# A change to a kernel

A Trainium2 kernel in raw Bass for eight cores. Each change is traced through the code before it is run; then its result is given, and at the end why.

## The inputs

From the reference program:

~~~python
D_MODEL = 1024
BATCH = 1
SEQ = 512
DEPTH = 1
CHUNK = 64
ATT_HEADS = 16
ATT_KV_HEADS = 2
ATT_HEAD_DIM = 64
ATT_GROUP = ATT_HEADS // ATT_KV_HEADS
WINDOW = 128
WINDOW_CHUNKS = WINDOW // CHUNK
ATT_Q_W = ATT_HEADS * ATT_HEAD_DIM
ATT_KV_W = ATT_KV_HEADS * ATT_HEAD_DIM
DN_HEADS = 8
DN_KEY_DIM = 128
DN_VAL_DIM = 128
DN_QK_W = DN_HEADS * DN_KEY_DIM
DN_V_W = DN_HEADS * DN_VAL_DIM
CONV_K = 4
CONV_W = 2 * DN_QK_W + DN_V_W
N_BRANCHES = 2
IN_SPLITS = (ATT_Q_W, ATT_KV_W, ATT_KV_W, CONV_W, DN_HEADS, DN_HEADS, DN_V_W, N_BRANCHES * D_MODEL)
IN_COLS = sum(IN_SPLITS)
D_FF = 4 * D_MODEL
EPS = 1e-6
NEG_BIG = -1e30
kernel_name = "hybrid_swa_sink_gated_deltanet_block"
_drawn_inputs = setup_inputs
def setup_inputs(seed: int = 0) -> dict:
    key = jax.random.key(seed)
    ks = jax.random.split(key, 16)
    f32 = jnp.float32
    def normal(k, shape, scale):
        return jax.random.normal(k, shape, f32) * scale
    x = normal(ks[0], (BATCH, SEQ, D_MODEL), 1.0)
    norm_mix_w = 1.0 + normal(ks[1], (DEPTH, D_MODEL), 0.02)
    w_in = normal(ks[2], (DEPTH, D_MODEL, IN_COLS), D_MODEL ** -0.5)
    b_gate = normal(ks[3], (DEPTH, N_BRANCHES * D_MODEL), 0.02)
    attn_sinks = normal(ks[4], (DEPTH, ATT_HEADS), 0.5)
    conv_w = normal(ks[5], (DEPTH, CONV_K, CONV_W), CONV_K ** -0.5)
    a_log = jnp.log(jax.random.uniform(ks[6], (DEPTH, DN_HEADS), f32, 1.0, 16.0))
    dt = jnp.exp(jax.random.uniform(ks[7], (DEPTH, DN_HEADS), f32, math.log(1e-3), math.log(1e-1)))
    dt_bias = dt + jnp.log(-jnp.expm1(-dt))
    dn_norm_w = 1.0 + normal(ks[8], (DEPTH, DN_VAL_DIM), 0.02)
    w_branch_attn = normal(ks[9], (DEPTH, ATT_Q_W, D_MODEL), ATT_Q_W ** -0.5)
    w_branch_delta = normal(ks[10], (DEPTH, DN_V_W, D_MODEL), DN_V_W ** -0.5)
    w_out = normal(ks[11], (DEPTH, D_MODEL, D_MODEL), D_MODEL ** -0.5)
    norm_mlp_w = 1.0 + normal(ks[12], (DEPTH, D_MODEL), 0.02)
    w_mlp_up = normal(ks[13], (DEPTH, D_MODEL, D_FF), D_MODEL ** -0.5)
    w_mlp_down = normal(ks[14], (DEPTH, D_FF, D_MODEL), 0.5 * D_FF ** -0.5)
    final_norm_w = 1.0 + normal(ks[15], (D_MODEL,), 0.02)
    return {"x": x, "norm_mix_w": norm_mix_w, "w_in": w_in, "b_gate": b_gate,
            "attn_sinks": attn_sinks, "conv_w": conv_w, "a_log": a_log, "dt_bias": dt_bias,
            "dn_norm_w": dn_norm_w, "w_branch_attn": w_branch_attn,
            "w_branch_delta": w_branch_delta, "w_out": w_out, "norm_mlp_w": norm_mlp_w,
            "w_mlp_up": w_mlp_up, "w_mlp_down": w_mlp_down, "final_norm_w": final_norm_w}
def setup_inputs(seed=0):
    import zlib
    import numpy as np
    out = dict(_drawn_inputs(seed))
    spreads = {}
    factors = {'norm_mix_w': 4.726,
     'b_gate': 8.0,
     'attn_sinks': 8.0,
     'dn_norm_w': 8.0,
     'norm_mlp_w': 18.808,
     'final_norm_w': 8.08}
    for name, (base, spread) in spreads.items():
        noise = np.random.default_rng([zlib.crc32(name.encode()), seed]).standard_normal(out[name].shape)
        drawn = base * np.exp(spread * noise) if base else spread * noise
        out[name] = __import__('jax').numpy.asarray(drawn.astype(out[name].dtype))
    for name, factor in factors.items():
        out[name] = (out[name] * factor).astype(out[name].dtype)
    return out
~~~

## The kernel

This version passes the check below. Parts that the changes do not touch are left out, as marked.

~~~python
import math
from contextlib import ExitStack
import concourse.bass as bass
from concourse import mybir
from concourse.alu_op_type import AluOpType as ALU
F32 = mybir.dt.float32
F32R = mybir.dt.float32r
ACT = mybir.ActivationFunctionType
AX_X = mybir.AxisListType.X
CORES = 8
P = 128
D = 1024
S = 512
KT = D // P
# ... lines 15 to 17 left out
NB = S // P
# ... lines 19 to 35 left out
for _n, _w in (("mix", KT), ("mlp", KT), ("conv", 96), ("alog", NH), ("dtb", NH), ("sinks", 8), ("dnw", 1)):
# ... lines 37 to 39 left out
HEAD = N_PAR + KT * B32
SLOTS = {}
_at = 0
for _n, _w in (("kv", 1), ("aq", 4), ("ga", 4), ("dz", 4), ("gd", 4), ("dq", 4), ("bra", 4), ("brd", 4), ("out", 4),
               ("up0", 4), ("up1", 4), ("up2", 4), ("up3", 4), ("down", 16)):
    SLOTS[_n] = _at
    _at += _w
N_SLOTS = _at
ACC_BANK = {"kv": 3, "aq": 3, "ga": 3, "dz": 3, "gd": 3, "dq": 6, "dq_b": 7, "bra": 0, "brd": 1, "out": 0, "up0": 1,
            "up1": 0, "up2": 1, "up3": 0, "down": 1}
ACCS = list(ACC_BANK)
HALF_BANKS = {"brd": (1, 6), "out": (0, 7)}
K_ORDER = {"brd": range(8), "out": (0, 1, 4, 5, 2, 3, 6, 7), "up0": (0, 1, 4, 5, 2, 3, 6, 7)}
N_ACC_ACT = ACCS.index("bra")
def done(acc):
    acc = acc.removesuffix("_b")
    return SLOTS[acc] + (16 if acc == "down" else 1 if acc == "kv" else 4)
RING_0 = 6
GROW = [(16, (("att", 0), ("arg", 0))),
        (22, (("late_ring", 0), ("raw", 0))),
# ... lines 60 to 67 stand in the diff
N_SMALL = 737
N_KV = 16
RK = 2
MAP = {}
_at = 0
for _n, _w in (("par", N_PAR), ("wbd", KT * B32), ("x", KT * S), ("k", NH * S), ("v", NB * NH * P), ("raw", RK * D), ("vtmp", 2 * S),
               ("own", KT * P), ("sub", 3 * D), ("arg", 2 * D), ("qt", NH * C), ("att", 2 * S + P),
               ("zaq", S), ("const", N_CONST), ("dz", S), ("ga", S), ("gd", S), ("x1", S),
               ("yt", S), ("small", N_SMALL), ("ring", RING_0 * SLOT)):
    MAP[_n] = _at
    _at += _w
ARENA = _at
EARLY = 2 * KT * S + 2 * RK * D
LATE = {}
_at = 0
for _n, _w in (("tt", NB * NH * P), ("dinv", NB * NH * C), ("late_ring", SLOT), ("bias", 3 * S),
# ... lines 84 to 88 left out
def build(nc, x_t, x_own, w_kv, w_own, row_params, consts, scr_g, out):
    with ExitStack() as ctx:
        def sem(name):
            return ctx.enter_context(nc.semaphore(name))
        arena = ctx.enter_context(nc.sbuf_tensor("arena", [P, ARENA], F32))
        with ExitStack() as early:
            h_hi = early.enter_context(nc.sbuf_tensor("h_hi", [P, KT, S], F32R))
            h_lo = early.enter_context(nc.sbuf_tensor("h_lo", [P, KT, S], F32R))
# ... lines 97 to 99 left out
        ps = ctx.enter_context(nc.psum_tensor("ps", [P, 8, 512], F32))
        def flat(name, n, off=0):
            return arena[:, MAP[name] + off:MAP[name] + off + n]
        def grid(name, a, b, off=0):
            return flat(name, a * b, off).rearrange("p (a b) -> p a b", a=a)
        def lflat(name, n, off=0):
            return late[:, LATE[name] + off:LATE[name] + off + n]
        def heads(bank, n=NH):
            return ps[:, bank:bank + 2, :].rearrange("p b (h n) -> p (b h) n", n=P)
        xt = grid("x", KT, S)
        lmat = flat("x", NB * NH * P).rearrange("p (t h n) -> p t h n", t=NB, h=NH)
        kT = grid("k", NH, S)
        vt = flat("v", NB * NH * P).rearrange("p (t h n) -> p t h n", t=NB, h=NH)
        dinv = lflat("dinv", NB * NH * C).rearrange("p (t h n) -> p t h n", t=NB, h=NH)
        raw = grid("raw", RK, D)
        vtmp = grid("vtmp", 2, S)
        l_blk, x_blk, t_blk = (flat("sub", D, D * i).rearrange("p (i j) -> p i j", i=B32) for i in range(3))
        l_diag = flat("sub", D, 2 * D).rearrange("p (q j) -> p q j", q=B32)
        xt_diag = flat("sub", D).rearrange("p (q n) -> p q n", q=B32)
        x_diag = flat("sub", D, 2 * D).rearrange("p (q n) -> p q n", q=B32)
        ST, R, VN = (grid("sub", NH, P, D * i) for i in range(3))
        own = grid("own", KT, P)
        ksq = grid("v", NH, S)
        zq = lflat("zq", D)
        q_tmp, q_sq = zq[:, 0:S], zq[:, S:D]
        g_rows = flat("zaq", P)[0:B32]
        sq_rows = flat("vtmp", S)
        ks_rows = flat("yt", S)
        qT = grid("qt", NH, C)
        at = lflat("at", S).rearrange("p (h n) -> p h n", h=NH)
        zaq, dz, ga, gd, x1, yt = (flat(n, S) for n in ("zaq", "dz", "ga", "gd", "x1", "yt"))
        cst = {n: flat("const", w, o) for n, (o, w) in CONSTS.items()}
        par = {n: flat("par", w, o) for n, (o, w) in PAR.items()}
        conv_w = par["conv"].rearrange("p (b t) -> p b t", t=4)
        wbd = grid("wbd", KT, B32)
        rstd_b = flat("x1", S)
        xsq = grid("v", KT, S)
        tt = lflat("tt", NB * NH * P).rearrange("p (t h n) -> p t h n", t=NB, h=NH)
        bias_a, bias_d, fnw = (lflat("bias", S, S * i) for i in range(3))
        k_dup = flat("att", 256)
        v_tok = flat("att", P, 256)
        k_t2 = flat("att", 256, 384)
        q_s = flat("att", S, 640)
        z_tmp = lflat("z", D)
        tail_of = [lmat[:, 0], lmat[:, 1], lflat("z", D).rearrange("p (h n) -> p h n", h=NH)]
        a_t = flat("k", 4 * S).rearrange("p (j c a n) -> p j c a n", j=4, c=4, a=2)
# ... lines 146 to 148 left out
        def small(n):
            at_small[0] += n
            assert at_small[0] <= N_SMALL
            return flat("small", n, at_small[0] - n)
        ones, eps_c, lnq_c, zero_c = small(P), small(1), small(1), small(1)
        sp_y, sp_t = small(64), small(64)
        sp_y3, sp_t3 = (a.rearrange("p (t n) -> p t n", t=NB) for a in (sp_y, sp_t))
        beta, g, G, g_neg, e_g = (small(32) for _ in range(5))
        ss, ss_e, s_inv, s_col, acol, vcol, tcol, glast = (small(32) for _ in range(8))
        ealog = small(8)
        mx, es, den = small(8), small(8), small(8)
        ego, q_eps, oss, lms = small(4), small(4), small(4), small(4)
        ssx, rsx = small(3), small(2)
        def ring_size(s):
            return RING_0 + sum(len(places) for first, places in GROW if first <= s)
        def ring_place(s):
            if s < RING_0:
                return s
            for first, places in GROW:
                if first <= s < first + len(places):
                    return ring_size(first - 1) + s - first
# ... lines 170 to 180 stand in the diff
            return cst[name][:, 0:w].unsqueeze(1).to_broadcast([P, n, w])
        bd_rows = flat("vtmp", S, S)
        def kv_bank(b):
            return (0, 1, 4, 5)[b] if b < 4 else b % 2
        x_in = [sem(f"x_in{i}") for i in range(4)]
        const_in, rows_in, g_out, e_own_in, out_sent = map(
            sem, ["const_in", "rows_in", "g_out", "e_own_in", "out_sent"])
        e_in = [sem(f"e_in{t}") for t in range(NB)]
        raw_in = [sem(f"raw_in{i}") for i in range(RK)]
        own_in = [sem(f"own_in{i}") for i in range(RING_SIZE)]
        (init_ok, xsq_a, xsq_v, ss_mm, sq_ok, sq_mm, rstd_ok, wbd_ok, hhi_ok, hlo_ok, own_ok, bd_mm, bd_ok, bdt_mm,
         sp_dve, sp_act, g_ok, gc_mm, gr_ok, gc_ok, gexp_ok) = map(sem, [
             "init_ok", "xsq_a", "xsq_v", "ss_mm", "sq_ok", "sq_mm", "rstd_ok", "wbd_ok", "hhi_ok", "hlo_ok",
             "own_ok", "bd_mm", "bd_ok", "bdt_mm", "sp_dve", "sp_act", "g_ok", "gc_mm", "gr_ok", "gc_ok", "gexp_ok"])
        whi_ok, w_ok, kv_mm, normed, tap0_ok, tap, conv_ok, silu_ok, vtr_mm, vt_ok = map(
            sem, ["whi_ok", "w_ok", "kv_mm", "normed", "tap0_ok", "tap", "conv_ok", "silu_ok", "vtr_mm", "vt_ok"])
# ... lines 197 to 203 left out
        (own_mm, acc_a, acc_v, qtr_mm, qtap, qconv_ok, q_ok, qsq_ok, qss_mm, kq_mm,
         at_ok, ks_mm, rt_ok, r_ok, vn_mm, vn_ok, su_mm, s_ok, o_mm, o_dve, oa_ok, oms_ok,
         of_ok, on_ok, y_ok, ytr_mm, yt_ok) = map(sem, [
             "own_mm", "acc_a", "acc_v", "qtr_mm", "qtap", "qconv_ok", "q_ok", "qsq_ok", "qss_mm", "kq_mm",
             "at_ok", "ks_mm", "rt_ok", "r_ok", "vn_mm", "vn_ok", "su_mm", "s_ok",
# ... lines 209 to 220 left out
        def _(sp):
            def load_kv(b):
                if b >= RK:
                    sp.wait_ge(w_ok, b - RK + 1)
                sp.dma_start(raw[:, b % RK, :], w_kv[b]).then_inc(raw_in[b % RK], 16)
            def load_own(*slots):
                for s in slots:
                    grown = [n for n, (first, places) in enumerate(GROW) if first <= s < first + len(places)]
                    if grown == [0]:
                        sp.wait_ge(pv_mm, 1)
                    elif grown == [1]:
                        sp.wait_ge(kv_mm, N_KV)
                    elif grown == [2]:
                        sp.wait_ge(z6_mm, 2)
                    elif grown == [3]:
                        sp.wait_ge(u6_mm, 2)
                    elif grown == [4]:
# ... lines 238 to 252 stand in the diff
                if i == 0:
                    load_kv(0)
            load_kv(1)
            load_kv(2)
            load_own(0)
            load_kv(3)
            load_own(1)
            load_kv(4)
            load_own(2)
            load_kv(5)
            load_own(3, 4)
            load_kv(6)
            load_own(5)
            load_kv(7)
            load_own(6)
            load_kv(8)
            load_own(7)
            load_kv(9)
            load_own(8)
            load_kv(10)
            load_own(9, 10)
            load_kv(11)
            load_own(11)
# ... lines 276 to 290 stand in the diff
        @block.gpsimd
        def _(pool):
            pool.memset(flat("sub", D, D), 0.0).then_inc(xz_ok, 1)
            pool.wait_ge(xz_ok, 1)
            pool.memset(flat("sub", D, D)[:, 0:D:B32 + 1], 1.0).then_inc(xz_ok, 1)
            def lo(b):
                pool.wait_ge(whi_ok, b + 1)
                if b >= RK:
                    pool.wait_ge(kv_mm, b - RK + 1)
                pool.tensor_tensor(w_lo[:, b % RK, :], raw[:, b % RK, :], w_hi[:, b % RK, :].bitcast(F32),
                                   ALU.subtract).then_inc(w_ok, 1)
            pool.wait_ge(x_in[0], 16)
            pool.tensor_tensor(wbd, wbd, cols(par["mix"], KT, B32), ALU.mult).then_inc(wbd_ok, 1)
            pool.wait_ge(w_ok, 2)
            lo(2)
            for i in range(4):
                pool.wait_ge(x_in[i], 16)
            pool.tensor_tensor(own, xt[:, :, S - P:S], cols(par["mix"], KT), ALU.mult).then_inc(own_ok, 1)
            pool.wait_ge(rstd_ok, 1)
            pool.wait_ge(own_ok, 1)
            pool.tensor_tensor(own, own, rstd_b[:, S - P:S].unsqueeze(1).to_broadcast([P, KT, P]), ALU.mult).then_inc(own_ok, 1)
# ... lines 312 to 314 left out
            pool.memset(lflat("tt", NB * NH * P), 0.0).then_inc(tt0_ok, 1)
            pool.memset(lflat("dinv", NB * NH * C)[0:B32], 0.0).then_inc(tt0_ok, 1)
            pool.wait_ge(tt0_ok, 2)
            pool.wait_ge(xd_ok, 2)
            for b in (3, 2, 1, 0):
                rows = slice(B32 * b, B32 * b + B32)
                pool.tensor_copy(tt[rows, :, :, rows].rearrange("p t h i -> p (t h) i"), xt_diag[rows]).then_inc(pl_ok, 1)
                if b < 2:
                    pool.tensor_copy(dinv[rows, :, :, rows].rearrange("p t h j -> p (t h) j"), x_diag[rows]).then_inc(pl_ok, 1)
            pool.wait_ge(rows_in, 32)
# ... lines 325 to 330 left out
            pool.tensor_tensor(q_sq, flat("qt", S), flat("qt", S), ALU.mult).then_inc(qsq_ok, 1)
        @block.tensor
        def _(pe):
            ident = cst["ident"]
            def products(out_ap, lhs, rhs, first, last):
                m = None
                for n, (a, b) in enumerate(((0, 0), (0, 1), (1, 0))):
                    m = pe.matmul(out_ap, lhs[a], rhs[b], start=first and n == 0, stop=last and n == 2)
                return m
            def kv_block(b, k_tiles=range(KT)):
                if k_tiles[0] == 0:
                    pe.wait_ge(w_ok, b + 1)
                    if b >= 4:
                        pe.wait_ge(conv_ok, b - 3 if b < 6 else b - 1)
                for k in k_tiles:
                    if b == 0:
                        pe.wait_ge(hlo_ok, k + 1)
                    w = [h[:, b % RK, P * k:P * k + P] for h in (w_hi, w_lo)]
                    m = products(ps[:, kv_bank(b), :], w, (h_hi[:, k, :], h_lo[:, k, :]), k == 0, k == KT - 1)
                if k_tiles[-1] == KT - 1:
                    m.then_inc(kv_mm, 1)
            def acc_wait(name):
                for prev in reversed(ACCS[:ACCS.index(name)]):
                    if ACC_BANK[prev] == ACC_BANK[name]:
                        n = ACCS.index(prev)
                        pe.wait_ge(*((acc_a, n + 1) if n < N_ACC_ACT else (acc_v, n - N_ACC_ACT + 1)))
                        return
            def own_rows(k):
                return own[:, k, C:P]
# ... lines 360 to 367 stand in the diff
                for i in range(slot0, slot0 + n_slots):
                    w = arrived(SLOTS[name] + i)
                    for kk in range(2):
# ... lines 371 to 377 stand in the diff
            def query_slot(i):
                w = arrived(SLOTS["dq"] + i)
# ... lines 380 to 390 stand in the diff
                    pe.wait_ge(xsq_v, i + 1)
                for k in (2 * i, 2 * i + 1):
                    grp = k % 4
                    ms = pe.matmul(ps[32 * grp:32 * grp + 32, 2, :], ones[:, 0:B32], xsq[:, k, :], start=k < 4, stop=k >= 4)
                if i == 3:
# ... lines 396 to 401 stand in the diff
                kv_block(0, range(2 * i, 2 * i + 2))
            kv_block(1, range(0, 2))
            pe.wait_ge(sq_ok, 1)
            pe.matmul(ps[:, 6, :], ones, sq_rows, start=True, stop=True).then_inc(sq_mm, 1)
            kv_block(1, range(2, KT))
            pe.wait_ge(bd_ok, 1)
            pe.wait_ge(const_in, 16)
            for t in range(NB):
                m = pe.matmul(ps[:, 7, 16 * t:16 * t + 16], bd_rows[:, P * t:P * t + P], cst["sum32"],
                              start=t == 0, stop=True, skip_group_check=True)
            m.then_inc(bdt_mm, 1)
            kv_block(2, range(0, 5))
            pe.wait_ge(g_ok, 1)
            pe.wait_ge(rstd_ok, 1)
            for n, lhs in enumerate((cst["tri"], cst["later"], ones)):
                pe.matmul(ps[:, 6, 32 * n:32 * n + 32], lhs, g, start=n == 0, stop=True, skip_group_check=True)
            pe.matmul(ps[0:B32, 6, P:2 * P], g, cst["tri"], start=False, stop=True, skip_group_check=True)
            pe.matmul(ps[:, 6, 96:104], cst["tri_own"], g[:, 24:32], start=False, stop=True,
                      skip_group_check=True).then_inc(gc_mm, 1)
            kv_block(2, range(5, KT))
            kv_block(3)
            pe.wait_ge(own_ok, 2)
# ... lines 424 to 430 stand in the diff
                pe.wait_ge(silu_ok, 2 * p + 2)
                if p == 0:
                    pe.wait_ge(conv_ok, 4)
                if p == 1:
                    pe.wait_ge(gexp_ok, 5)
                    pe.wait_ge(sp_dve, 2)
                if p == 2:
                    pe.wait_ge(scm_ok, 1)
                if p >= 2:
                    pe.wait_ge(l_ok, p - 1)
                for hh in range(2):
                    for t in range(NB):
                        tok = slice(P * t, P * t + P)
                        m = pe.matmul(heads(4 + 2 * (p % 2))[:, 4 * hh + t, :], kT[:, 2 * p + hh, tok], kT[:, 2 * p + hh, tok],
                                      start=t == 0, stop=True, skip_group_check=True)
                m.then_inc(gram_mm, 1)
# ... lines 447 to 466 left out
            def scores():
                pe.wait_ge(qat_ok, 1)
                pe.wait_ge(l_ok, 1)
                for hl in range(2):
                    rows = slice(64 * hl, 64 * hl + 64)
                    for half in range(2):
                        for cc in range(2):
                            m = pe.matmul(heads(4)[:, 4 * hl + 2 * half + cc, :],
                                          q_s[rows, 256 * half + P * cc:256 * half + P * cc + P],
                                          k_t2[rows, P * half:P * half + P], start=half == 0 and cc == 0, stop=True,
# ... lines 477 to 479 left out
                pe.wait_ge(kat_ok, 2)
                pe.wait_ge(sc_dve, 1)
                for j in range(2):
                    m = pe.transpose(ps[:, 2, P * j:P * j + P], k_dup[:, P * j:P * j + P], ident)
                m.then_inc(kat_mm, 1)
            def queries_t():
                pe.wait_ge(kat_ok, 3)
                for c in range(4):
                    m = pe.transpose(ps[:, 2, P * c:P * c + P], zaq[:, P * c:P * c + P], ident)
                m.then_inc(qat_mm, 1)
            kv_block(4)
            own_slot("aq", 0)
            pe.wait_ge(sq_ok, 1)
            key_square_rows(0)
            kv_block(5)
            key_square_cols(0)
# ... lines 496 to 511 stand in the diff
            key_square_cols(1)
            grams(3)
            own_slot("ga", 1)
            kv_block(9)
            own_slot("ga", 2)
            kv_block(10)
            value_rows(0)
            pe.wait_ge(pn_ok, 1)
            pe.wait_ge(l_ok, 4)
            for a in range(8):
                m = pe.transpose(heads(6)[:, a, :], pr[:, a, :], ident)
            m.then_inc(pt_mm, 1)
            own_slot("ga", 3)
            kv_block(11)
            value_rows(1)
            own_slot("dz", 0)
            pe.wait_ge(pt_ok, 1)
            pe.wait_ge(vt_ok, 2)
            for hl in range(2):
                for half in range(2):
                    m = pe.matmul(ps[64 * hl:64 * hl + 64, 2, 256 * half:256 * half + 256],
                                  v_tok[:, 64 * half:64 * half + 64], pt[:, 4 * hl + 2 * half:4 * hl + 2 * half + 2, :],
                                  start=half == 0, stop=True, skip_group_check=True)
            m.then_inc(pv_mm, 1)
            kv_block(12)
            value_rows(2)
            own_slot("dz", 1)
            value_rows(3)
            kv_block(13)
            own_slot("dz", 2)
            own_slot("dz", 3)
            value_rows(4)
            kv_block(14)
            own_slot("gd", 0)
            value_rows(5)
            kv_block(15)
            own_slot("gd", 1)
# ... lines 549 to 559 left out
            def uw32(tp):
                pe.wait_ge(z_ok, 2 * tp + 2)
                up0, dn0 = tiles[0]
                for i in range(16):
# ... lines 564 to 569 left out
                    m = pe.matmul(ps[dn0, 4 * tp, 32 * i:32 * i + 32], z_of[up0, tp, i, :], x_diag[up0, q, :],
                                  start=i == 0, stop=True, skip_group_check=True)
                m.then_inc(wb_mm, 1)
            def z64(p):
# ... lines 574 to 576 left out
                for h in range(NH):
                    for i in range(2):
                        m = pe.matmul(ps[64 * i:64 * i + 64, 4 * p, C * h:C * h + C], lmat[C:P, 2 * p + i, h, 0:C],
                                      tt[C:P, 2 * p + i, h, C:P], start=h == 0, stop=True, skip_group_check=True)
# ... lines 581 to 590 left out
            def key_rows(t):
                bank = (4, 0, 4)[t]
                for h in range(NH):
                    m = pe.transpose(heads(bank)[:, h, :], kT[:, h, P * t:P * t + P], ident)
# ... lines 595 to 597 left out
            own_slot("gd", 2)
# ... lines 599 to 602 left out
            own_slot("gd", 3)
# ... lines 604 to 628 left out
            def new_values(t):
                for g_, hs in enumerate(halves):
                    if t:
                        pe.wait_ge(r_ok, 2 * (t - 1) + g_ + 1)
                        pe.wait_ge(s_ok, 2 * (t - 1) + g_ + 1)
                    for h in hs:
                        m = pe.matmul(heads(6)[:, h, :], tt[:, t, h, :], (R[:, h, :] if t else vt[:, 0, h, :]),
                                      start=h % 4 == 0, stop=True, skip_group_check=True)
                    m.then_inc(vn_mm, 1)
            def state_update(t):
                for g_, hs in enumerate(halves):
# ... lines 640 to 644 left out
                    m.then_inc(su_mm, 1)
# ... lines 646 to 654 left out
            folded("bra", folded_t(yt), 1, 0)
            new_values(1)
            state_update(1)
            folded("bra", folded_t(yt), 1, 1)
# ... lines 659 to 669 left out
            for h in range(NH):
                half, c = h // 4, h % 4
                m = pe.matmul(ps[64 * half:64 * half + 64, 3, c:c + 1], q_sq[:, C * h:C * h + C], ones[:, 0:1],
                              start=c == 0, stop=True, skip_group_check=True)
            m.then_inc(qss_mm, 1)
            for h in range(NH):
                half, c = h // 4, h % 4
                m = pe.matmul(ps[64 * half:64 * half + 64, 4, P * c:P * c + P], qT[:, h, :], ST[:, h, :], start=c == 0,
# ... lines 678 to 681 left out
            for h in range(NH):
                half, c = h // 4, h % 4
                m = pe.matmul(ps[64 * half:64 * half + 64, 5, P * c:P * c + P], at[:, h, :], VN[:, h, :], start=c == 0,
                              stop=True, skip_group_check=True)
            m.then_inc(o_mm, 1)
            folded("bra", folded_t(yt), 2, 2)
            pe.wait_ge(y_ok, 1)
            for c in range(4):
                m = pe.transpose(ps[:, 2 + c // 2, P * c:P * c + P], dz[:, P * c:P * c + P], ident)
                if c % 2:
                    m.then_inc(ytr_mm, 1)
            pe.wait_ge(yt_ok, 1)
            def half_rows(name, nh, lhs, slots, signal=None):
                bank = HALF_BANKS[name][nh]
                for i in slots:
                    w = arrived(SLOTS[name] + i)
                    for kk in range(2):
# ... lines 699 to 705 stand in the diff
                    if nh == 1:
                        m.then_inc(own_mm, 1)
            def turned(nh, src, bank, signal):
                for c in range(2 * nh, 2 * nh + 2):
                    m = pe.transpose(ps[:, bank, P * c:P * c + P], src[:, P * c:P * c + P], ident)
                m.then_inc(signal, 1)
            y_rows = folded_t(zq[:, 0:S])
            half_rows("brd", 0, y_rows, range(1))
            pe.wait_ge(y_ok, 2)
            half_rows("brd", 0, y_rows, range(1, 4), half_mm)
            half_rows("brd", 1, y_rows, range(0, 2))
            pe.wait_ge(mg_ok, 1)
            turned(0, gd, 3, mgt_mm)
            half_rows("brd", 1, y_rows, range(2, 4))
            merged = folded_t(yt)
            pe.wait_ge(mgt_ok, 1)
# ... lines 722 to 728 left out
            pe.wait_ge(half_ok, 2)
            turned(0, x1, 3, xnt_mm)
            half_rows("out", 1, merged, range(2, 4))
            def row_sums(n):
                pe.wait_ge(sx_ok, n + 1)
                pe.matmul(ps[:, 4, n:n + 1], cst["fold"], ssx[:, n:n + 1], start=True, stop=True,
                          skip_group_check=True).then_inc(sx_mm, 1)
            pe.wait_ge(xnt_ok, 1)
            acc_wait("up0")
            for i in range(4):
                if i == 1:
                    pe.wait_ge(acc_v, 3)
                    turned(1, x1, 2, xnt_mm)
                if i == 2:
                    pe.wait_ge(xnt_ok, 2)
                w = arrived(SLOTS["up0"] + i)
# ... lines 745 to 751 stand in the diff
                pe.wait_ge(acc_v, 4 + j)
                if j >= 2:
                    pe.wait_ge(at2_ok, j - 1)
                for c in range(4):
                    m = pe.transpose(ps[:, 2 + j % 2, P * c:P * c + P],
                                     (zq[:, 0:S], zq[:, S:D])[j % 2][:, P * c:P * c + P], ident)
                m.then_inc(atr_mm, 1)
            for j in range(4):
                if j:
                    folded(f"up{j}", folded_t(dz))
                if j == 0:
                    row_sums(0)
                else:
                    mlp_rows(j - 1)
            def a_rows(k):
                return a_t[:, k // 8, k % 4, (k // 4) % 2, :]
            for j in range(4):
                if j == 1:
                    mlp_rows(3)
                if j == 0:
                    pe.wait_ge(at2_ok, 3)
                if j == 3:
                    pe.wait_ge(at2_ok, 4)
                folded("down", a_rows, 4 if j < 3 else 2, 4 * j, 28)
            pair = [arrived(SLOTS["down"] + i) for i in (14, 15)]
            for nh in range(2):
                for i in range(2):
                    for kk in range(2):
# ... lines 780 to 786 stand in the diff
                m = pe.matmul(ps[:, 4, 1:2], cst["fold"], ssx[:, n + 1:n + 2], start=n == 0, stop=n == 1, skip_group_check=True)
            m.then_inc(sx_mm, 1)
        @block.scalar
        def _(act):
            def hi(b):
                act.wait_ge(raw_in[b % RK], 16 * (b // RK + 1))
                if b >= RK:
                    act.wait_ge(kv_mm, b - RK + 1)
                act.activation(w_hi[:, b % RK, :], raw[:, b % RK, :], ACT.Copy).then_inc(whi_ok, 1)
            def copy_acc(name, dst):
                act.wait_ge(own_mm, done(name))
                act.activation(dst, ps[:, ACC_BANK[name], :], ACT.Copy).then_inc(acc_a, 1)
            def tap0(b):
                v = kT[:, b, :] if b < NH else vtmp[:, b % 2, :]
                act.wait_ge(normed, b + 1)
                if b >= NH + 2:
                    act.wait_ge(vtr_mm, b - NH - 1)
# ... lines 804 to 822 left out
            for k in range(KT):
# ... lines 824 to 830 left out
            act.dma_start(flat("const", N_CONST), consts).then_inc(const_in, 16)
# ... lines 832 to 836 left out
            act.activation(rstd_b, ps[:, 6, :], ACT.Ln, bias=eps_c, scale=1.0 / (B32 * D)).then_inc(sp_act, 1)
# ... lines 838 to 845 left out
            act.activation(sp_t, sp_t, ACT.Ln, bias=1.0).then_inc(sp_act, 1)
# ... lines 847 to 858 left out
            for half in range(2):
                rows = slice(64 * half, 64 * half + 64)
                act.activation(ego[rows], ps[rows, 6, 96 + 4 * half:100 + 4 * half], ACT.Exp).then_inc(gexp_ok, 1)
# ... lines 862 to 866 left out
            act.wait_ge(hlo_ok, KT)
# ... lines 868 to 900 left out
            copy_acc("aq", zaq)
# ... lines 902 to 958 left out
            act.wait_ge(own_mm, done("dz"))
            act.activation(dz, ps[:, ACC_BANK["dz"], :], ACT.Silu).then_inc(acc_a, 1)
# ... lines 961 to 975 left out
            def uw_copies(tp):
# ... lines 977 to 979 left out
                for a, (up, dn) in enumerate(tiles):
                    act.activation(tt[up, 2 * tp:2 * tp + 2, :, dn].rearrange("p t h n -> p (t h) n"),
# ... lines 982 to 992 left out
            def u6_copy(p):
                act.wait_ge(u6_mm, p + 1)
                act.activation(tt[0:C, 2 * p, :, C:P], ps[0:64, 2 - p, :].rearrange("p (h n) -> p h n", h=NH), ACT.Copy,
# ... lines 996 to 1008 left out
            for half in range(2):
                act.activation(zq[:, S * half:S * half + S], ps[:, 6 + half, :], ACT.Copy).then_inc(acc_a, 1)
            def new_value_copies(t):
                for g_ in range(2):
                    hs = slice(4 * g_, 4 * g_ + 4)
                    act.wait_ge(vn_mm, 2 * t + g_ + 1)
                    if t:
                        act.wait_ge(su_mm, 2 * (t - 1) + g_ + 1)
# ... lines 1017 to 1020 left out
            act.activation(lflat("at", S), lflat("at", S), ACT.Exp).then_inc(e_ok, 1)
# ... lines 1022 to 1027 left out
            act.activation(flat("qt", S), flat("qt", S), ACT.Silu).then_inc(q_ok, 1)
# ... lines 1029 to 1033 left out
            act.activation(lms, lms, ACT.Exp, scale=-0.5, bias=lnq_c).then_inc(of_ok, 1)
# ... lines 1035 to 1041 left out
            def row_scale(n, part, ready):
                act.wait_ge(acc_v, ready)
                act.activation(flat("sub", S, D)[:, part], x1[:, part], ACT.Square, accum_out=ssx[:, n:n + 1]).then_inc(sx_ok, 1)
# ... lines 1045 to 1048 left out
                act.activation(r, ps[:, 4, n // 2:n // 2 + 1], ACT.Ln, bias=eps_c, scale=1.0 / D).then_inc(rx_ok, 1)
# ... lines 1050 to 1059 left out
        def _(dve):
# ... lines 1061 to 1070 left out
            for k in range(KT):
# ... lines 1072 to 1234 left out
            def u6_odd(p):
                dve.wait_ge(u6_mm, p + 1)
                dve.tensor_scalar(tt[0:C, 2 * p + 1, :, C:P], ps[64:P, 2 - p, :].rearrange("p (h n) -> p h n", h=NH), -1.0, None,
# ... lines 1238 to 1265 left out
            for t in range(NB):
                if t:
                    for g_ in range(2):
# ... lines 1269 to 1273 left out
                        dve.tensor_tensor(R[:, hs, :], vt[:, t, hs, :], R[:, hs, :], ALU.subtract).then_inc(r_ok, 1)
# ... lines 1275 to 1284 left out
                if t < NB - 1:
                    for g_ in range(2):
                        hs = slice(4 * g_, 4 * g_ + 4)
                        dve.wait_ge(su_mm, 2 * t + g_ + 1)
                        if t == 0:
                            dve.tensor_copy(ST[:, hs, :], heads(6)[:, hs, :]).then_inc(s_ok, 1)
                        else:
                            for h in range(4 * g_, 4 * g_ + 4):
                                m = dve.scalar_tensor_tensor(out=ST[:, h, :], in0=ST[:, h, :],
                                                             scalar=glast[:, 8 * t + h:8 * t + h + 1],
                                                             in1=heads(6)[:, h, :], op0=ALU.mult, op1=ALU.add)
                            m.then_inc(s_ok, 1)
            dve.wait_ge(qss_mm, 1)
            dve.tensor_scalar(q_eps, ps[:, 3, 0:4], EPS, EPS * EPS, ALU.mult, ALU.add).then_inc(oa_ok, 1)
            o_rows = flat("sub", S, D)
            o4 = o_rows.rearrange("p (c n) -> p c n", c=4)
            dve.wait_ge(o_mm, 1)
            dve.tensor_tensor(o4, ps[:, 4, :].rearrange("p (c n) -> p c n", c=4), cols(ego, 4), ALU.mult).then_inc(o_dve, 1)
            dve.wait_ge(o_dve, 1)
# ... lines 1304 to 1310 stand in the diff
            dve.wait_ge(o_dve, 4)
            dve.wait_ge(oa_ok, 1)
            dve.scalar_tensor_tensor(out=oss, in0=oss, scalar=1.0 / (P * P), in1=q_eps, op0=ALU.mult, op1=ALU.add).then_inc(oms_ok, 1)
            dve.wait_ge(acc_a, ACCS.index("dz") + 1)
            dve.tensor_tensor(dz, dz, o_rows, ALU.mult).then_inc(on_ok, 1)
            dve.wait_ge(on_ok, 1)
            dve.wait_ge(of_ok, 2)
            dz4 = dz.rearrange("p (c n) -> p c n", c=4)
            dve.tensor_tensor(dz4, dz4, cols(lms, 4), ALU.mult).then_inc(y_ok, 1)
            dve.wait_ge(ytr_mm, 2)
            dve.tensor_scalar(zq[:, 256:S], ps[:, 3, 256:S], par["dnw"], None, ALU.mult).then_inc(y_ok, 1)
            dve.wait_ge(sig_ok, 2)
            dve.wait_ge(own_mm, done("bra"))
            dve.tensor_tensor(ga, ga, ps[:, ACC_BANK["bra"], :], ALU.mult).then_inc(acc_v, 1)
            for nh in range(2):
                part = slice(256 * nh, 256 * nh + 256)
                dve.wait_ge(*((half_mm, 1) if nh == 0 else (own_mm, done("brd"))))
# ... lines 1328 to 1333 left out
            dve.wait_ge(rows_in, 32)
            mlp_scale = par["mlp"].rearrange("p (a c) -> p c a", a=2)
            for nh in range(2):
# ... lines 1337 to 1341 left out
                dve.tensor_tensor(dz[:, part].rearrange("p (c a n) -> p c a n", c=2, a=2),
# ... lines 1343 to 1360 left out
            dve.wait_ge(rows_in, 32)
# ... lines 1362 to 1370 left out
def kernel(x, norm_mix_w, w_in, b_gate, attn_sinks, conv_w, a_log, dt_bias, dn_norm_w, w_branch_attn, w_branch_delta,
# ... lines 1372 to 1376 left out
    def slots(m, order=None):
        m = np.asarray(m).reshape(-1, P, D)
        m = m if order is None else m[list(order)]
        return m.reshape(-1, 2, P, D).transpose(0, 2, 1, 3).reshape(-1, P, SLOT)
    conv_cols = w[:, COL_CONV + D:COL_CONV + 3 * D]
    w_kv = np.ascontiguousarray(conv_cols.reshape(KT, P, N_KV, P).transpose(2, 1, 0, 3).reshape(N_KV, P, D))
    w_bd = np.zeros((P, KT, B32), w.dtype)
    w_bd[:, :, 0:16] = w[:, COL_BETA:COL_DZ].reshape(KT, P, 16).transpose(1, 0, 2)
    w_bd = w_bd.reshape(P, KT * B32)
    up = np.asarray(w_mlp_up)[0]
    mats = {"kv": w[:, COL_K:COL_CONV].reshape(KT, P, 256).transpose(1, 0, 2).reshape(1, P, SLOT),
            "aq": slots(w[:, COL_Q:COL_Q + D]), "dq": slots(w[:, COL_CONV:COL_CONV + D]), "dz": slots(w[:, COL_DZ:COL_GATE]),
            "ga": slots(w[:, COL_GATE:COL_GATE + D]), "gd": slots(w[:, COL_GATE + D:]),
            "bra": slots(np.asarray(w_branch_attn)[0]), "brd": slots(np.asarray(w_branch_delta)[0]),
            "out": slots(np.asarray(w_out)[0], K_ORDER["out"]),
            **{f"up{j}": slots(up[:, D * j:D * j + D], K_ORDER.get(f"up{j}")) for j in range(4)},
            "down": slots(np.asarray(w_mlp_down)[0])}
    w_own = np.concatenate([mats[n] for n in SLOTS], axis=0)
    p, a = np.arange(P)[:, None], np.arange(8)[None, :]
    sink_head = 8 * (a // 2 % 2) + 2 * (2 * (a % 2) + p // C) + a // 4
    rows = {"mix": np.asarray(norm_mix_w)[0].reshape(KT, P).T, "mlp": np.asarray(norm_mlp_w)[0].reshape(KT, P).T,
# ... lines 1398 to 1402 left out
        return np.repeat(np.asarray(v).reshape(2, S), C, axis=0)
    bg = np.asarray(b_gate)[0]
    row_params = np.ascontiguousarray(np.concatenate([fold_row(bg[:D]), fold_row(bg[D:]), fold_row(final_norm_w)], axis=1))
# ... lines 1406 to 1408 left out
    for c in range(CORES):
        x_c = padded[C * c:C * c + S]
        in_maps.append({
            "x_t": np.concatenate([params, w_bd, x_c.T.reshape(KT, P, S).transpose(1, 0, 2).reshape(P, KT * S)], axis=1),
            "x_own": np.ascontiguousarray(xs[C * c:C * c + C].reshape(C, 2, S).transpose(1, 0, 2).reshape(P, S)),
            "w_kv": w_kv, "w_own": w_own, "row_params": row_params,
# ... lines 1415 to 1423 left out
~~~

## The check

Each version is built for the chip and then run in the instruction-level simulator with its race detector on. The run must end, and the outputs must be finite and agree with the reference within bounds. A version can fail by a data race, a semaphore race, a deadlock, NaN or inf, wrong values, a read of memory that it has not written, or a refusal by the build. The simulator fills memory that was never written with NaN and refuses most reads of bytes that still belong to an earlier tile. The race detector takes semaphore waits and drains, with what follows from them, as order. Queue order serves between TensorE's matmuls and transposes, except in the row-tile case below; on another engine it does not order a compute instruction's write after an earlier compute instruction's read, whatever the distance. It also counts as data races, when nothing orders them, two engines on one PSUM bank and 32-partition quadrant, reads included; two matmuls from different row tiles of one tiling mode into one bank and quadrant; and two Pool instructions in which different Q7 cores both read or both write the same 16 partitions, the cores being counted from each operand's start partition. A wait on an engine's compute instruction covers its earlier compute instructions. Most reads of SBUF or PSUM bytes last written under another tensor's name are refused, padding included.

## Change 1, to the kernel above

~~~diff
--- before.py
+++ after.py
@@ -60,8 +60,12 @@
         (28, (("x", 2 * D),)),
         (31, (("dinv", 0),)),
         (32, (("vtmp", 0),)),
-        (35, (("v", 0), ("tt", 0), ("x", 0))),
-        (39, (("v", 2 * D), ("k", 2 * D), ("tt", 2 * D)))]
+        (33, (("v", 0, "tt", 0),)),
+        (35, (("own", 0, "x", 0),)),
+        (37, (("v", D, "tt", D),)),
+        (39, (("v", 2 * D, "tt", 2 * D),)),
+        (40, (("x", D, "z", 0),)),
+        (41, (("v", 3 * D, "tt", 3 * D), ("k", 2 * D)))]
 ADDED = [place for _, places in GROW for place in places]
 RING_SIZE = RING_0 + len(ADDED)
 SLOT = 2 * D
@@ -170,11 +174,19 @@
             return ring_place(s - ring_size(s))
         def ring_uses(s):
             return sum(ring_place(r) == ring_place(s) for r in range(s + 1))
+        def area(name, off):
+            return (flat if name in MAP else lflat)(name, D, off)
         def ring(s):
             if ring_place(s) < RING_0:
+                at_ring = SLOT * ring_place(s)
+                return area("ring", at_ring), area("ring", at_ring + D)
+            name, off, *other = ADDED[ring_place(s) - RING_0]
+            return area(name, off), area(*(other or (name, off + D)))
+        def whole(s):
+            if ring_place(s) < RING_0:
                 return flat("ring", SLOT, SLOT * ring_place(s))
-            name, off = ADDED[ring_place(s) - RING_0]
-            return (flat if name in MAP else lflat)(name, SLOT, off)
+            name, off, *other = ADDED[ring_place(s) - RING_0]
+            return None if other else (flat if name in MAP else lflat)(name, SLOT, off)
         def cols(a, n, w=P):
             return a.unsqueeze(2).to_broadcast([P, n, w])
         def mat(name, n=NH, w=P):
@@ -238,15 +250,24 @@
                         sp.wait_ge(vtr_mm, NH)
                         sp.wait_ge(own_mm, done("dq"))
                     elif grown == [5]:
-                        sp.wait_ge(vn_mm, NB)
-                        sp.wait_ge(r_ok, 2)
-                        sp.wait_ge(su_mm, NB)
+                        sp.wait_ge(vn_mm, 2)
                     elif grown == [6]:
-                        sp.wait_ge(vn_mm, 2 * NB)
-                        sp.wait_ge(r_ok, 2 * (NB - 1))
+                        sp.wait_ge(su_mm, 2)
+                    elif grown == [7]:
+                        sp.wait_ge(vn_mm, 4)
+                    elif grown == [8]:
+                        sp.wait_ge(vn_mm, 6)
+                    elif grown == [9]:
+                        sp.wait_ge(su_mm, 6)
+                    elif grown == [10]:
+                        sp.wait_ge(vn_mm, 8)
                     elif s >= RING_0:
                         sp.wait_ge(own_mm, s - ring_size(s) + 1)
-                    sp.dma_start(ring(s), w_own[s]).then_inc(own_in[ring_place(s)], 16)
+                    if whole(s) is not None:
+                        sp.dma_start(whole(s), w_own[s]).then_inc(own_in[ring_place(s)], 16)
+                    else:
+                        for kk in range(2):
+                            sp.dma_start(ring(s)[kk], w_own[s, :, D * kk:D * kk + D]).then_inc(own_in[ring_place(s)], 16)
             cuts = [0, HEAD + 2 * S, HEAD + 4 * S, HEAD + 6 * S, HEAD + 8 * S]
             for i in range(4):
                 sp.dma_start(arena[:, cuts[i]:cuts[i + 1]], x_t[:, cuts[i]:cuts[i + 1]]).then_inc(x_in[i], 16)
@@ -276,15 +297,16 @@
             load_kv(12)
             load_own(12)
             load_kv(13)
-            load_own(13)
+            load_own(13, 14)
             load_kv(14)
-            load_own(14)
+            load_own(15, 16, 17)
             load_kv(15)
-            load_own(*range(15, 23))
+            load_own(*range(18, 23))
+            sp.dma_start(lflat("bias", 3 * S), row_params).then_inc(rows_in, 16)
+            load_own(*range(23, 28))
             sp.wait_ge(conv_ok, N_KV)
             sp.dma_start(x1, x_own).then_inc(rows_in, 16)
-            sp.dma_start(lflat("bias", 3 * S), row_params).then_inc(rows_in, 16)
-            load_own(*range(23, N_SLOTS))
+            load_own(*range(28, N_SLOTS))
             sp.wait_ge(fin_ok, 1)
             sp.dma_start(out, x1).then_inc(out_sent, 16)
             sp.wait_ge(out_sent, 16)
@@ -360,8 +382,8 @@
             def folded_t(view):
                 return lambda k: view.rearrange("p (c a n) -> p c a n", c=4, a=2)[:, k % 4, k // 4, :]
             def arrived(s):
-                pe.wait_ge(own_in[ring_place(s)], 16 * ring_uses(s))
-                return ring(s).rearrange("p (k n) -> p k n", k=2)
+                pe.wait_ge(own_in[ring_place(s)], (16 if whole(s) is not None else 32) * ring_uses(s))
+                return ring(s)
             def folded(name, lhs, n_slots=4, slot0=0, total=8):
                 if slot0 == 0:
                     acc_wait(name)
@@ -371,7 +393,7 @@
                         k = 2 * i + kk
                         for half in range(2):
                             m = pe.matmul(ps[64 * half:64 * half + 64, ACC_BANK[name], :], lhs(k),
-                                          w[:, kk, 512 * half:512 * half + 512], start=k == 0, stop=k == total - 1)
+                                          w[kk][:, 512 * half:512 * half + 512], start=k == 0, stop=k == total - 1)
                     m.then_inc(own_mm, 1)
             def own_slot(name, i):
                 folded(name, own_rows, 1, i)
@@ -380,11 +402,10 @@
                 for kk in range(2):
                     k = 2 * i + kk
                     for half in range(2):
-                        m = pe.matmul(ps[:, 6 + half, :], own[:, k, :], w[:, kk, 512 * half:512 * half + 512],
+                        m = pe.matmul(ps[:, 6 + half, :], own[:, k, :], w[kk][:, 512 * half:512 * half + 512],
                                       start=k == 0, stop=k == 7)
                 m.then_inc(own_mm, 1)
             pe.wait_ge(init_ok, 1)
-            pe.wait_ge(wbd_ok, 1)
             for i in range(KT // 2):
                 pe.wait_ge(xsq_a, i + 1 if i < 3 else 5)
                 if i < 3:
@@ -396,6 +417,8 @@
                     ms.then_inc(ss_mm, 1)
                 for k in (2 * i, 2 * i + 1):
                     grp = (k + 2) % 4
+                    if k == 0:
+                        pe.wait_ge(wbd_ok, 1)
                     mb = pe.matmul(ps[32 * grp:32 * grp + 32, 3, :], wbd[:, k, :], xt[:, k, :], start=k < 4, stop=k >= 4)
                 if i == 3:
                     mb.then_inc(bd_mm, 1)
@@ -424,7 +447,7 @@
             pe.wait_ge(bd_ok, 1)
             pe.wait_ge(own_in[0], 16)
             for k in range(KT):
-                m = pe.matmul(ps[:, 3, 0:256], own[:, k, :], ring(0).rearrange("p (k n) -> p k n", k=KT)[:, k, :],
+                m = pe.matmul(ps[:, 3, 0:256], own[:, k, :], whole(0).rearrange("p (k n) -> p k n", k=KT)[:, k, :],
                               start=k == 0, stop=k == KT - 1)
             m.then_inc(own_mm, 1)
             def grams(p):
@@ -496,16 +519,17 @@
             grams(0)
             own_slot("aq", 1)
             kv_block(6)
+            own_slot("aq", 2)
             key_pairs_t()
-            own_slot("aq", 2)
             own_slot("aq", 3)
             grams(1)
             kv_block(7)
             pe.wait_ge(acc_a, ACCS.index("aq") + 1)
             queries_t()
             own_slot("ga", 0)
+            kv_block(8, range(0, 1))
             scores()
-            kv_block(8, range(0, 5))
+            kv_block(8, range(1, 5))
             key_square_rows(1)
             kv_block(8, range(5, KT))
             grams(2)
@@ -699,7 +723,7 @@
                         k = K_ORDER[name][2 * i + kk]
                         for half in range(2):
                             c0 = 512 * half + 256 * nh
-                            m = pe.matmul(ps[64 * half:64 * half + 64, bank, 0:256], lhs(k), w[:, kk, c0:c0 + 256],
+                            m = pe.matmul(ps[64 * half:64 * half + 64, bank, 0:256], lhs(k), w[kk][:, c0:c0 + 256],
                                           start=i == 0 and kk == 0, stop=i == 3 and kk == 1)
                     if i == 3 and nh == 0:
                         m.then_inc(signal, 1)
@@ -745,7 +769,7 @@
                 for kk in range(2):
                     for half in range(2):
                         m = pe.matmul(ps[64 * half:64 * half + 64, ACC_BANK["up0"], :],
-                                      folded_t(dz)(K_ORDER["up0"][2 * i + kk]), w[:, kk, 512 * half:512 * half + 512],
+                                      folded_t(dz)(K_ORDER["up0"][2 * i + kk]), w[kk][:, 512 * half:512 * half + 512],
                                       start=i == 0 and kk == 0, stop=i == 3 and kk == 1)
                 m.then_inc(own_mm, 1)
             def mlp_rows(j):
@@ -780,7 +804,7 @@
                         for half in range(2):
                             c0 = 512 * half + 256 * nh
                             m = pe.matmul(ps[64 * half:64 * half + 64, (5, 6)[nh], 0:256], a_rows(28 + 2 * i + kk),
-                                          pair[i][:, kk, c0:c0 + 256], start=i == 0 and kk == 0, stop=i == 1 and kk == 1)
+                                          pair[i][kk][:, c0:c0 + 256], start=i == 0 and kk == 0, stop=i == 1 and kk == 1)
                 m.then_inc(own_mm, 1)
             for n in range(2):
                 pe.wait_ge(sx_ok, n + 2)
@@ -1304,7 +1328,7 @@
             dve.wait_ge(o_mm, 2)
             dve.tensor_tensor(o_rows, o_rows, ps[:, 5, :], ALU.add).then_inc(o_dve, 1)
             dve.wait_ge(o_dve, 2)
-            sq4 = lflat("z", S).rearrange("p (c n) -> p c n", c=4)
+            sq4 = flat("sub", S, D + S).rearrange("p (c n) -> p c n", c=4)
             dve.tensor_tensor(sq4, o4, o4, ALU.mult).then_inc(o_dve, 1)
             dve.wait_ge(o_dve, 3)
             dve.tensor_reduce(oss, sq4, AX_X, ALU.add).then_inc(o_dve, 1)
~~~

### Trace

1. The hunks in order.
 - GROW: the two three-place groups (35, 39) become six groups at 33, 35, 37, 39, 40 and 41. Five of their places are split pairs: v/tt for three slots, plus own/x and x/z. Slot 41 takes v 3D/tt 3D and slot 42 takes k 2D.
 - `area`, `ring` and `whole`: a slot becomes two [P, D] halves, and `whole` is None for split places.
 - `load_own`: waits for groups 5 to 10 are rewritten on `vn_mm` and `su_mm`. A split place gets two DMAs on one semaphore.
 - SP order: slots 14 to 17 are loaded earlier, `bias` moves before slots 23-27, and x1 moves after them.
 - `arrived`: threshold 16 or 32 per use, and it returns a tuple. Users index `w[kk][:, ...]`, and the kv slot uses `whole(0)`.
 - PE: the `wbd_ok` wait moves to k == 0, "aq" 2 comes before `key_pairs_t`, and `scores` comes after the first k tile of block 8.
 - DVE: `sq4` moves from late "z" to "sub" at D+S.

2. Slot numbers: kv 0, aq 1-4, ga 5-8, dz 9-12, gd 13-16, dq 17-20, bra 21-24, brd 25-28, out 29-32, up0 33-36, up1 37-40, up2 41-44, up3 45-48, down 49-64. Ring sizes: 6, then 8 at 16, 10 at 22, 11 at 28, 12 at 31, 13 at 32, 14 at 33, 15 at 35, 16 at 37, 17 at 39, 18 at 40, 20 at 41.

3. Is the reuse still one to one? First trips: 6 takes place 0, and 15 takes slot 9's place 3. Middle: 34 → slot 20 → place 0, 36 → 21 → place 1, 38 → 22 → place 8. Last: 64 → 44 → place 2. Each reuse waits `own_mm >= s - ring_size(s) + 1`; for 38 that is 23, meaning slot 22 is consumed. No place is given twice.

4. Do the split counts match? Place 13 holds slots 33 and 53. Each issues two DMAs of 16, so the waits are 32 and 64. The second pair goes out only after `own_mm >= 34`, which implies the first 32 arrived. The Trainium skill's DMA page says only the full count means landed; the wait here is the full count of both. Both forms have the right shape for `w[kk][:, 512*half:...]`.

5. Are the v/tt waits sufficient? `new_values(0)` reads `vt[:, 0]` and `tt[:, 0]`, and both halves give `vn_mm` 2. For t = 1, DVE reads `vt[:, 1]` before `r_ok` 2, and PE waits `r_ok, 2 * (t - 1) + g_ + 1` before `vn_mm` 4. For t = 3, `r_ok` 6 precedes `vn_mm` 8. These hold. k 2D to 4D is clear of `a_t` (`flat("k", 4 * S)`, 0 to 2D), and it still waits for `vn_mm` 8.

6. x and z. `tail_of` is `[lmat[:, 0], lmat[:, 1], z]`. The readers are the state updates, two `su_mm` each, so x 0 at 2 and x D with z at 6 cover them. The old `sq4` user of z is moved out.

7. `sq4` in "sub" D+S to 2D is the upper half of R. PE last reads it in `new_values(3)`, and DVE writes it after `dve.wait_ge(o_mm, 2)`. `o_rows` occupies D to D+S, disjoint. `wait_ge(o_dve, 3)` precedes the reduction.

8. Own at slot 35. Which bytes are these, and who holds them? The printed MAP order is `("vtmp", 2 * S)`, `("own", KT * P)`, `("sub", 3 * D)`. Since 2*S = 1024 and KT*P = 1024, vtmp is followed directly by own.

9. The unchanged group `(32, (("vtmp", 0),))` is a whole slot: `(flat if name in MAP else lflat)(name, SLOT, off)` with SLOT = 2*D = 2048. `flat` slices the arena from MAP["vtmp"] for 2048 floats with no bound by name. Slot 32 therefore covers vtmp (1024) and all of own (1024). Its wait `sp.wait_ge(own_mm, done("dq"))` fits this, since own must be dead before slot 32 lands.

10. Slot 35 is group index 6: `sp.wait_ge(su_mm, 2)`, then the kk = 0 DMA to `area("own", 0)`, 1024 floats at MAP["own"]. These are exactly the second 1024 floats of slot 32's destination.

11. Does anything order the two? SP issues slot 32, then 33 (`vn_mm` 2), 34 (`own_mm` 21) and 35 (`su_mm` 2). None waits for `own_in[12]`, slot 32's completion. PE waits on slot 32 only in `half_rows("out", ...)`, i = 3, far after `state_update(0)`. The DMA page states that DMAs on one queue are not ordered without a completion wait. That leaves two unordered writes to one range.

12. The reader is also unprotected. Slot 32's `w[1]` is its second k tile, k = 7 of out. It is read in both half passes of "out", after bra and brd. Slot 35's DMA waits only for the first state update, so it also races those reads, and it would replace out weights with up0 weights. `own_mm >= 33` would be the consumption of slot 32, and no wait on that path asks for it.

13. Remaining: SP order. Slot 14 waits `own_mm` 9 (ga 3, before block 11), 15 waits 10, and 16 and 17 wait `pv_mm` 1, all before load_kv(15). Block 15 is needed by PE after pv, and `hi(15)` needs `kv_mm` 14, itself after pv. No cycle shows.

14. `bias` now follows slot 22, which waits `kv_mm` 16, so the early w_hi bytes beneath it are consumed. The printed `rows_in` waits ask for 32, the sum of both loads. x1 still follows `conv_ok`, now also `own_mm` 18 through slot 27; Pool's consumers behind `rows_in` are partly left out, and no printed line forms a cycle.

15. `wbd_ok` still precedes the first read of wbd. Block 8's first tile writes bank 0, while `scores` uses banks 4 and 5, so accumulation is untouched. It now needs `w_ok` 9 and `conv_ok` 7 before the scores; the ACT and DVE orders deciding that are left out, so it remains an unproved deadlock possibility.

16. Weighing: the overlap of slots 32 and 35 follows from printed constants on every schedule and is met at the loads themselves. Wrong values would come from the same bytes, but the race detector should report first. The deadlock question in step 15 is only possible. The forecast is a data race between slot 35's first half and slot 32 in own.

Verdict before the run: it fails with a data race (chance of passing: 4 in 100).

### Result

The version failed with a data race.

~~~text
RaceCondition: Single-core race (core 0)
WRITE(arena) without proper synchronization with prior op WRITE(arena) that updates own_in12 to 16, but this WRITE only waited on own_in12 >= 0. Both are SDMA packets (numbered per (queue, engine) ring, over the whole run, in the order their producers registered them): prior is packets on HWDGE queue of SP (qSPDynamicHW) engines 0,1,2,3,4,5,6,7,8,9,10,11,12,13,14,15 (#54 on engine 0); current is packets on HWDGE queue of SP (qSPDynamicHW) engines 0,1,2,3,4,5,6,7,8,9,10,11,12,13,14,15 (#58 on engine 0): same ring (engine 0), but no packet from #54 up to (not including) #58 carries DMB or WB, an [cut]
Prior Instruction I-149 :  SP DMACopy wait:S[own_mm]>=21 out=[dt.float32@arena_set+14729:[[40510, 128], [1, 2048]]] in=[dt.float32@w_own_set+8388608:[[2048, 128], [1, 2048]]] queue=qSPDynamicHW mode=Copy oob_is_err=True cce_op=AluOpType.bypass single_packet=False ant_dge_precooked=True  update:S[own_in12]+=16
Current Instruction I-156 :  SP DMACopy wait:S[su_mm]>=2 out=[dt.float32@arena_set+15753:[[40510, 128], [1, 1024]]] in=[dt.float32@w_own_set+9175040:[[2048, 128], [1, 1024]]] queue=qSPDynamicHW mode=Copy oob_is_err=True cce_op=AluOpType.bypass single_packet=False ant_dge_precooked=True  update:S[own_in14]+=16
~~~

## Trying a fix

Steps 9 to 11 found it: I-149 is slot 32 (8388608 / 262144), 2048 floats from 14729; I-156 is slot 35's own half, from 15753 = 14729 + 1024. It waits `su_mm` 2, never `own_in12`. Slot 35 needs bytes outside own: x 0 to 2D, dead at `su_mm` 4.

~~~diff
--- before.py
+++ after.py
@@ -62,8 +62,7 @@
         (32, (("vtmp", 0),)),
         (33, (("v", 0, "tt", 0),)),
-        (35, (("own", 0, "x", 0),)),
+        (35, (("x", 0),)),
         (37, (("v", D, "tt", D),)),
         (39, (("v", 2 * D, "tt", 2 * D),)),
-        (40, (("x", D, "z", 0),)),
         (41, (("v", 3 * D, "tt", 3 * D), ("k", 2 * D)))]
 ADDED = [place for _, places in GROW for place in places]
@@ -253,5 +252,5 @@
                         sp.wait_ge(vn_mm, 2)
                     elif grown == [6]:
-                        sp.wait_ge(su_mm, 2)
+                        sp.wait_ge(su_mm, 4)
                     elif grown == [7]:
                         sp.wait_ge(vn_mm, 4)
@@ -259,6 +258,4 @@
                         sp.wait_ge(vn_mm, 6)
                     elif grown == [9]:
-                        sp.wait_ge(su_mm, 6)
-                    elif grown == [10]:
                         sp.wait_ge(vn_mm, 8)
                     elif s >= RING_0:
~~~

Slot 35 takes both x halves after `state_update(1)`, so own belongs to slot 32's place alone. Slot 40 becomes a reuse of slot 23, slots 41 and 42 take places 17 and 18, and the reuse chain runs 20, 21, 22, 23, 24 onwards without a gap. Group 9 now waits `vn_mm` 8. Split slots keep 32 per use. The remaining risk is a second fault in the moved loads or in `scores`, whose neighbours are partly left out. Chance of passing: 77 in 100.

The patched version passed the check.

The run confirms that no race is left once slot 35 is out of own; the patched version was not run on a chip. The patch cures the fault by moving the bytes. It gives up own, z and one of 20 ring places: slot 40 reuses place 9, and x 0 now waits for `su_mm` 4. That this count covers every reader of x rests partly on the left-out body of `state_update`. The renumbered waits were not tested apart, and the moved `sq4` is kept though z is no longer a ring place.

## Why change 1 failed

The deciding rule is on the Trainium skill's DMA page: a later write on the same queue is not ordered after an earlier one without a wait for completion. Before the change slot 32 was the only ring place that reached own, and slot 35 went to v. A chip would be harmed too: even with the writes in order, nothing holds slot 35 until "out" has read slot 32 (not run).

The trace in hindsight. Steps 8 to 12 decided it, with the right pair, overlap and missing wait. One count is false. Step 1 says "Five of their places are split pairs: v/tt for three slots"; the GROW hunk has six: v/tt at 33, 37, 39 and 41, own/x at 35 and x/z at 40. The ring sizes, reuse places and thresholds of steps 2 to 4 recount correctly.

Step 6 rests on the left-out body of `state_update`, and step 14 on the left-out layout of `late` over the early buffers. Step 15's deadlock doubt is settled for the check: the patched version keeps the moved `scores` and runs to the end. It also keeps the SP order of steps 13 and 14 and the `sq4` move of step 7.

To carry over. When a change adds a weight-ring place inside a named buffer, compute the full extent of every existing place from its base and slot size, since a whole slot can run past its named buffer into the next one.
